# A change to a kernel

A Trainium2 kernel in raw Bass. Each change is traced through the code before it is run; then its result is given, and at the end why.

## The inputs

From the reference program:

~~~python
D_MODEL = 1024
BATCH = 1
SEQ = 256
DEPTH = 2
RET_HEADS = 4
RET_DK = 128
RET_DV = 128
FOX_HEADS = 8
FOX_DH = 64
D_FF = 2816
CHUNK = 128
Q_BLOCK = 128
ROPE_BASE = 10000.0
EPS = 1e-6
RET_QK = RET_HEADS * RET_DK
RET_V = RET_HEADS * RET_DV
FOX_W = FOX_HEADS * FOX_DH
IN_SPLITS = (RET_QK, RET_QK, RET_V, RET_V, FOX_W, FOX_W, FOX_W, FOX_HEADS, D_MODEL, D_MODEL)
IN_COLS = sum(IN_SPLITS)
GRID_W = 64
CTX_LEN = 256
HEAD_DIM = 64
A_Q_HEADS = 16
A_KV_HEADS = 4
A_GROUP = A_Q_HEADS // A_KV_HEADS
WINDOW = 128
BLOCK = 128
B_HEADS = D_MODEL // (2 * HEAD_DIM)
N_EXPERTS = 16
N_GROUPS = 4
GROUP_SIZE = N_EXPERTS // N_GROUPS
TOP_K = 2
GROUP_SCORE_K = 2
D_EXPERT = D_MODEL // 2
ROPE_THETA = 10000.0
N_A_LAYERS = (DEPTH + 1) // 2
N_B_LAYERS = DEPTH // 2
DEEPNORM_ALPHA = (2 * DEPTH) ** 0.25
DEEPNORM_BETA = (8 * DEPTH) ** -0.25
LN_EPS = 1e-6
SUBLN_EPS = 1e-5
NEG_INF = -1e30
ATTN_SCALE = HEAD_DIM ** -0.5
F32 = jnp.float32
_drawn_inputs = setup_inputs
def setup_inputs(seed=0):
    out = dict(first_inputs(seed))
    for name, value in second_inputs(seed + 1).items():
        if name != "x":
            out[name + "_2"] = value
    return out
def setup_inputs(seed=0):
    import zlib
    import numpy as np
    out = dict(_drawn_inputs(seed))
    spreads = {}
    factors = {'norm_ffn1': 3.225,
     'ret_norm': 16.758,
     'norm_ffn2': 3.668,
     'b_ada_2': 3.131,
     'sink_a_2': 56.348,
     'lambda_b_2': 6.026,
     'subln_b_2': 124.097,
     'b_forget': 3.361,
     'norm_final': 3.169}
    for name, (base, spread) in spreads.items():
        noise = np.random.default_rng([zlib.crc32(name.encode()), seed]).standard_normal(out[name].shape)
        drawn = base * np.exp(spread * noise) if base else spread * noise
        out[name] = __import__('jax').numpy.asarray(drawn.astype(out[name].dtype))
    for name, factor in factors.items():
        out[name] = (out[name] * factor).astype(out[name].dtype)
    return out
~~~

## The kernel

This version passes the check below. Parts that the changes do not touch are left out, as marked.

~~~python
from contextlib import ExitStack
import numpy as np
import concourse.bass as bass
from concourse import mybir
P = 128
D = 1024
FF = 2816
NE = 16
DE = 512
ALU = mybir.AluOpType
ACT = mybir.ActivationFunctionType
F32 = mybir.dt.float32
# ... lines 13 to 56 left out
class Count:
    def __init__(self, handle, known):
        self.handle, self.known, self.n, self.seen = handle, known, 0, {}
    def up(self, event=None, by=1):
        self.n += by
        if event is not None:
            self.also(event)
        return self.handle, by
    def also(self, event):
        assert event not in self.seen, event
        self.seen[event] = self.n
    def at(self, event):
        return self.handle, (1 if self.known is None else self.known[event])
# ... lines 70 to 73 left out
        self.e, self.met = e, {}
    def wait_ge(self, handle, value):
        if self.met.get(id(handle), 0) < value:
            self.met[id(handle)] = value
            self.e.wait_ge(handle, value)
# ... lines 79 to 86 left out
NSPLIT = 5
# ... lines 88 to 92 left out
ROW_RUNS = ("w_gate_2", "w_up_2", "w_down_2")
BEFORE = {"ffn0": None, "mix0": "ffn0", "ffn1": "mix0", "ffn2": "ffn1", "mix1": "ffn2", "ffn3": "mix1"}
def build(nc, A, out, consts, decay, known):
    with ExitStack() as ctx:
# ... lines 97 to 99 left out
        def count(name):
            counts[name] = Count(ctx.enter_context(nc.semaphore(name)), None if known is None else known[name])
            return counts[name]
        RAW = sb("RAW", [P, NRAW, 2048])
        HI = sb("HI", [P, NSPLIT, SUB], F32R)
        LO = sb("LO", [P, NSPLIT, SUB], F32R)
        FR = sb("FR", [P, 8192], F32R)
        CS = sb("CS", [P, 8, 32])
        XL = sb("XL", [P, 2, D])
        XC = sb("XC", [P, 2, D])
        HB = sb("HB", [P, 2, D])
        GB = sb("GB", [P, 2, D])
        SC = sb("SC", [P, 13700])
        CN = sb("CN", [P, sum(w for _, w in CONSTS)])
        SM = sb("SM", [P, 1340])
        CNT = sb("CNT", [P, 24], U32)
        IDX = sb("IDX", [P, 80], U32)
        ROW = sb("ROW", [P, 16], U32)
        MK = sb("MK", [P, 384], F32R)
        PS = [ctx.enter_context(nc.psum_tensor(f"PS{i}", [P, 512], F32)) for i in range(8)]
        HD = nc.dram_tensor("HD", [512, D], F32, kind="Internal").ap()
        MOD = nc.dram_tensor("MOD", [2, 2, 6144], F32, kind="Internal").ap()
        YD = nc.dram_tensor("YD", [NE * 512, D], F32, kind="Internal").ap()
        pe, act, dve, pool = (count(n) for n in ("pe_done", "act_done", "dve_done", "pool_done"))
        hi_done, lo_done = count("weight_hi_done"), count("weight_lo_done")
        raw_in = [count(f"weight_landed{i}") for i in range(NRAW)]
        first_in, const_in, ctx_in, fill_in, end_in, out_in = (count(n) for n in (
            "first_landed", "consts_landed", "ctx_landed", "fill_landed", "last_gains_landed", "out_landed"))
        bias_in, hid_in, fold_in, g1_in, g2_in = ([count(f"{n}{i}") for i in range(2)] for n in (
            "mod_bias_landed", "hidden_rows_landed", "fold_rows_landed", "attention_gate_landed", "expert_gate_landed"))
        x_in, mod_out, gain_in, hd_out, yd_out, yd_end, xg_in, yf_in, yg_in = ([count(f"{n}{i}") for i in range(2)] for n in (
            "x_landed", "mod_stored", "gain_landed", "hd_stored", "yd_stored", "yd_last_stored", "xg_landed",
            "first_results_landed", "second_results_landed"))
        more_pe, more_act, more_dve, more_gate, more_up, more_down, more_xg, more_yd = (count(f"more_{n}") for n in (
            "pe_done", "act_done", "dve_done", "gate_landed", "up_landed", "down_landed", "xg_landed", "yd_stored"))
        C, at = {}, 0
        for n, w in CONSTS:
            C[n] = CN[:, at:at + w]
            at += w
        ident = C["ident"]
        places_ = [0]
        def small(n):
            places_[0] += n
            assert places_[0] <= 1340
            return SM[:, places_[0] - n:places_[0]]
        gcol = small(48)
        bfor = [small(8) for _ in range(2)]
        sink, subln, rbias, lamb, crow = small(16), small(128), small(16), small(256), small(128)
        stat = small(512)
        ccol, csig = small(16), small(16)
        lt, l2, neglam, negsink = small(128), small(2), small(1), small(16)
        grow = SC[:, 13000:13128]
        XCF = XC[:, :, :].rearrange("p t d -> p (t d)")
        dec = XCF[:, 0:1024].rearrange("p (h b c) -> p h b c", h=4, b=2)
        rnorm = [XCF[:, 1024 + 512 * i:1536 + 512 * i] for i in range(2)]
        XTh = FR[:, 0:2048].rearrange("p (k t) -> p k t", k=8)
        XTl = FR[:, 2048:4096].rearrange("p (k t) -> p k t", k=8)
        X4h = FR[:, 0:4096].rearrange("p (k t) -> p k t", k=8)
        X4l = FR[:, 4096:8192].rearrange("p (k t) -> p k t", k=8)
        rs = [stat[:, t:t + 1] for t in range(2)]
        VX = SC[:, 10240:12288]
        def carve(*widths, at=0, limit=13700):
            pieces = []
            for w in widths:
                pieces.append(SC[:, at:at + w])
# ... lines 165 to 171 left out
        def half_of(t, v):
            return t[:, 512 * v:512 * v + 512]
# ... lines 174 to 179 left out
        def plan(name, w, k0, nk, c0, ncol, gain, whole=False):
            n, ks, mine = len(chunks), max(1, SUB // ncol), []
            chunks.append((w, k0, nk, c0, ncol, gain))
            for k in range(0, nk, ks):
                mine.append(len(parts))
                if whole:
# ... lines 186 to 192 left out
        def chunk_ap(n):
            w, k0, nk, c0, ncol, _ = chunks[n]
            a = A[w[0]]
# ... lines 196 to 210 left out
        def until(m):
            ends = [b for b in edge if b > m]
            end = min(turn_of(m) + NSPLIT, turn_of(ends[0]) if ends else len(splits))
            while end and not can_land(parts[splits[end - 1]][0], m):
                end -= 1
            return end
# ... lines 217 to 233 left out
        def hi_parts(e, q, m, most=NSPLIT):
            for _ in range(min(most, until(m) - split_hi[0])):
# ... lines 236 to 245 left out
                hi_done.also(j)
        def lo_parts(e, q, m, most=NSPLIT):
            for _ in range(min(most, until_low(m) - split_lo[0])):
# ... lines 249 to 259 left out
                lo_done.also(j)
        def load_chunks(e, q, m, end=None):
            while sent[0] < len(chunks):
                n = sent[0]
                if n == end:
# ... lines 265 to 280 left out
                e.dma_start(raw, chunk_ap(n)).then_inc(*raw_in[n % NRAW].up(by=16))
# ... lines 282 to 291 left out
        def pe_gemm(e, q, name, w, k0, nk, c0, ncol, xh, xl, tiles, banks, first, last, gain=None):
            for m in plan(name, w, k0, nk, c0, ncol, gain):
# ... lines 294 to 296 left out
                for i, t in enumerate(tiles):
                    b = banks[i]
                    if first and k == 0:
                        pe_free(q, b)
                    o = PS[b][:, 0:ncol]
                    for j in range(kk):
                        h, ll = tile(xh, t)[:, k + j, :], tile(xl, t)[:, k + j, :]
                        end = last and k + j == nk - 1
                        e.matmul(o, h, hi[:, j, :], start=first and k + j == 0, stop=False)
                        e.matmul(o, h, lo[:, j, :], start=False, stop=False)
                        x = e.matmul(o, ll, hi[:, j, :], start=False, stop=end)
                    if end:
# ... lines 309 to 311 left out
                pe.also(f"used {m}")
# ... lines 313 to 318 left out
        def pe_by_tile(e, q, name, w, c0, xh, xl, tiles, banks, ready, gain=None):
            mine = of.get(name) or [m for k0 in (0, 4) for m in plan(name, w, k0, 4, c0, 512, gain)]
            for i, t in enumerate(tiles):
                ready(t)
                pe_free(q, banks[i])
                for m in mine:
# ... lines 325 to 338 left out
                    if i == len(tiles) - 1:
                        pe.also(f"used {m}")
# ... lines 341 to 354 left out
        def every(src, n, at=0):
# ... lines 356 to 365 left out
        def sp_start(e, q):
            e.dma_start(CN[:, 0:129], consts[:, 0:129]).then_inc(*first_in.up(by=16))
            for i, n in enumerate(("norm_ffn1", "norm_mix", "norm_ffn2")):
                e.dma_start(grow[16 * i:16 * i + 16, :],
                            A[n].rearrange("l (k p) -> (l k) p", p=P)).then_inc(*first_in.up(by=16))
            for t in range(2):
                e.dma_start(XL[:, t, :], A["x"][0, t * P:t * P + P, :]).then_inc(*x_in[t].up("x", by=16))
        def spread_rows(row):
            return row.partition_broadcast(P).rearrange("p a n -> p (a n)")
        def sp_consts(e, q):
            e.dma_start(CN[:, 129:], consts[:, 129:]).then_inc(*const_in.up(by=16))
            e.dma_start(XCF[:, 0:1024], decay).then_inc(*const_in.up(by=16))
            for l in range(2):
                e.dma_start(rnorm[l], spread_rows(A["ret_norm"][l:l + 1, :])).then_inc(*const_in.up(by=16))
                e.dma_start(bfor[l], spread_rows(A["b_forget"][l:l + 1, :])).then_inc(*const_in.up(by=16))
            e.dma_start(sink, spread_rows(A["sink_a_2"][0:1, :])).then_inc(*const_in.up(by=16))
            e.dma_start(subln, spread_rows(A["subln_b_2"][0:1, :])).then_inc(*const_in.up(by=16))
            e.dma_start(rbias, spread_rows(A["router_bias_2"].rearrange("(a n) -> a n", a=1))).then_inc(
                *const_in.up(by=16))
            e.dma_start(lamb, spread_rows(A["lambda_b_2"][0].rearrange("a n -> (a n)").rearrange(
                "(a n) -> a n", a=1))).then_inc(*const_in.up(by=16))
            e.dma_start(crow[0:8, :], A["c_2"][0].rearrange("(k p) -> k p", p=P)).then_inc(*const_in.up(by=16))
            e.dma_start(crow[8:16, :], A["c_ctx_2"].rearrange("(k p) -> k p", p=P)).then_inc(
                *const_in.up("all", by=16))
# ... lines 390 to 447 left out
        def pe_ffn(e, q, f):
# ... lines 449 to 477 left out
            pe.also(f"{s} done")
        def pe_ffn_out(e, q, s, w_out, j):
# ... lines 480 to 486 left out
            for k0 in range(0, pc // P, 2):
                for m in plan(f"{s} out {j}", w_out, c0 // P + k0, 2, 0, D, None):
# ... lines 489 to 491 left out
                    first = j == 0 and k == 0
                    for t in range(2):
                        a, b = tile(gh, t)[:, k, :], tile(gl, t)[:, k, :]
                        for h in range(2):
                            if first:
                                pe_free(q, 4 + 2 * t + h)
                            o = PS[4 + 2 * t + h][:, :]
                            hh, ll = half_of(hi[:, 0, :], h), half_of(lo[:, 0, :], h)
                            e.matmul(o, a, hh, start=first, stop=False)
# ... lines 501 to 503 left out
            pe.also(f"{s} out {j}")
        def pe_ffn_end(e, q, s, w_out, c0, gh, gl):
            mine = plan(f"{s} out 5", w_out, c0 // P, 2, 0, D, None)
            for t in range(2):
                for m in mine:
# ... lines 509 to 511 left out
                    for h in range(2):
                        o, hh, ll = PS[4 + 2 * t + h][:, :], half_of(hi[:, 0, :], h), half_of(lo[:, 0, :], h)
# ... lines 514 to 520 left out
                    if t == 1:
                        pe.also(f"used {m}")
        def act_ffn(e, q, f):
            s = f"ffn{f}"
            act_norm(e, q, s)
            for j in range(7):
# ... lines 527 to 550 left out
                for _ in range(FILLS[j]):
                    r = 256 * (fill_in.n // 16)
                    q.wait_ge(*const_in.at("all"))
                    e.dma_start(YD[r:r + 256, :].rearrange("(n p) d -> p n d", p=P),
                                CN[:, 0:D].unsqueeze(1).to_broadcast([P, 2, D])).then_inc(*fill_in.up(by=16))
            if f == 3:
                fill_in.also("all")
        def dve_ffn(e, q, f):
# ... lines 559 to 583 left out
            for t in range(2):
                for h in range(2):
                    xs = half_of(XL[:, t, :], h)
# ... lines 587 to 625 left out
        def pe_ada(e, q, s, groups):
            for l, g in groups:
                b = 5
                for k in range(8):
                    for m in plan(f"ada {l}{g}{k}", ("w_ada_2", l), k, 1, 2048 * g, 2048, None, whole=True):
# ... lines 631 to 640 left out
                pe.also(f"ada {l}{g}")
                freed[b] = [(dve, f"mod {l}{g}")]
        def act_ada(e, q, s, groups, stage, stage_free):
            for i, (l, g) in enumerate(groups):
# ... lines 645 to 650 left out
                for r in range(2):
                    e.dma_start(stage[v][r:P:32, :], A["b_ada_2"][l, 2048 * g:2048 * g + 2048].rearrange(
                        "(j c) -> j c", j=4)).then_inc(*bias_in[v].up(by=16))
                bias_in[v].also(f"bias {l}{g}")
# ... lines 655 to 659 left out
                for r in range(2):
                    e.dma_start(MOD[l, r, 2048 * g:2048 * g + 2048].rearrange("(j c) -> j c", j=4),
                                stage[v][r:P:32, :]).then_inc(*mod_out[v].up(by=16))
                mod_out[v].also(f"mod {l}{g}")
# ... lines 664 to 692 left out
        m_ps = SC[:, 10752:11264]
# ... lines 694 to 698 left out
        def pe_mix(e, q, l):
# ... lines 700 to 713 left out
            def narrow():
# ... lines 715 to 724 left out
                pe.also(f"used {m}")
# ... lines 726 to 758 left out
            for h in range(5):
# ... lines 760 to 767 left out
                if h:
                    g, p = h - 1, m_p[(h - 1) % 3]
                    v0, v1 = (half_of(m_v, t)[:, P * g:P * g + P] for t in range(2))
# ... lines 771 to 791 left out
            for i in range(11):
# ... lines 793 to 826 left out
                if 0 <= i - 2 < 8:
                    for u in (2 * i - 4, 2 * i - 3):
# ... lines 829 to 832 left out
                        for j in range(1 + t):
                            at = P * ((1 + t) * (u % 2) + j)
                            x = e.matmul(PS[6 + t][:, 64 * h:64 * h + 64], m_ps[:, at:at + P],
                                         half_of(m_fv, j)[:, 64 * h:64 * h + 64], start=j == 0, stop=j == t)
# ... lines 837 to 861 left out
            pe.also(f"{s} branches")
# ... lines 863 to 873 left out
            pe.also(f"{s} done")
        def act_mix(e, q, l):
# ... lines 876 to 902 left out
            keep("rv", lambda t: half_of(m_v, t), ACT.Copy, lambda t: rs[t])
            parts_of("fv")
            keep("fv", lambda t: half_of(m_fv, t), ACT.Copy, lambda t: rs[t])
# ... lines 906 to 914 left out
            keep("rg", lambda t: half_of(m_g, t), ACT.Silu, lambda t: rs[t])
# ... lines 916 to 920 left out
            for t in range(2):
                e1, e2 = m_lf[:, 24 * t + 8:24 * t + 16], m_lf[:, 24 * t + 16:24 * t + 24]
                q.wait_ge(*dve.at(f"{s} ff one {t}"))
# ... lines 924 to 981 left out
        def dve_mix(e, q, l):
# ... lines 983 to 1030 left out
            def decay_one(t):
                z, e1 = (m_lf[:, 24 * t + 8 * i:24 * t + 8 * i + 8] for i in range(2))
                q.wait_ge(*act.at(f"{s} ff exp {t}"))
                e.tensor_scalar(e1, e1, 1.0, None, ALU.add).then_inc(*dve.up(f"{s} ff one {t}"))
# ... lines 1035 to 1071 left out
            def ret_gate(t):
# ... lines 1073 to 1078 left out
                e.tensor_tensor(m_tok[t], m_tok[t], half_of(m_g, t), ALU.mult).then_inc(*dve.up(f"{s} gated {t}"))
# ... lines 1080 to 1120 left out
            for h in range(2):
                for wo, go in (("w_o_ret", "gr"), ("w_o_fox", "gf")):
# ... lines 1123 to 1126 left out
                    for t in range(2):
                        m, y = half_of(HB[:, t, :], h), PS[bank[f"{s} {wo}{h} {t}"]][:, :]
# ... lines 1129 to 1144 left out
            for h in range(2):
                lo_parts(e, q, of[f"{s} y{h}"][0])
                for t in range(2):
                    if t:
                        parts_of(f"y{h}")
                    xs = half_of(XL[:, t, :], h)
# ... lines 1151 to 1153 left out
        def pool_mix(e, q, l):
# ... lines 1155 to 1167 left out
            for t in range(2):
# ... lines 1169 to 1172 left out
                e.tensor_tensor(half_of(m_g, t), half_of(m_g, t), rnorm[l], ALU.mult).then_inc(
# ... lines 1174 to 1187 left out
        def sp_gain(e, q, name, row, slot):
            e.dma_start(GB[:, slot, :], spread_rows(row)).then_inc(*gain_in[slot].up(name, by=16))
        def act_row(e, q, landed, event, l, which, sec, dst):
            q.wait_ge(*mod_out[side[l, sec // 2]].at(f"mod {l}{sec // 2}"))
            e.dma_start(dst, spread_rows(MOD[l, which:which + 1, 1024 * sec:1024 * sec + 1024])).then_inc(
                *landed.up(event, by=16))
        h_sc, h_sh = ([SC[:, c + 2048 * w:c + 2048 * w + 1024] for w in range(2)] for c in (4096, 5120))
        def act_ctx(e, q):
# ... lines 1196 to 1201 left out
            e.dma_start(XC[:, :, :], A["ctx_2"][0].rearrange("(t p) d -> p t d", p=P)).then_inc(
                *ctx_in.up("ctx", by=16))
# ... lines 1204 to 1286 left out
        def dve_modulate_folded(e, q, s, stats, which, dsts, G, B, free):
            for t in range(2):
# ... lines 1289 to 1291 left out
                free(t)
# ... lines 1293 to 1296 left out
        def dve_add_half(e, q, s, g, h, u, src, gate):
            xs = half_of(stream(g), h)
            e.tensor_tensor(u, src, half_of(gate, h), ALU.mult).then_inc(*dve.up(f"{s} gated {g}{h}"))
# ... lines 1300 to 1335 left out
        a_hb = [half_of(HB[:, b, :], v) for b in range(2) for v in range(2)]
        a_p = [a_p2, a_p3, *a_hb[2:], *a_hb[:2], a_p0, a_p1]
        a_pt = [[a_tok0, a_tok1], [SC[:, 12676:13188], SC[:, 13188:13700]]]
# ... lines 1339 to 1359 left out
        def pe_attn_a(e, q):
# ... lines 1361 to 1391 left out
            for i in range(n + 5):
# ... lines 1393 to 1416 left out
                if 0 <= j < n:
# ... lines 1418 to 1432 left out
                    if m % 4 == 3:
                        name = f"{s} oT {t}{m // 4}"
                        bank[name] = 6 + m // 4
                        pe.also(name)
# ... lines 1437 to 1444 left out
                elif 0 <= j < n:
                    q.wait_ge(*pool.at(f"{s} normed {2 * j + 1}"))
                    b = pe_turn(e, q, f"{s} pT {2 * j}", blocks(a_p[2 * j % 8], 2) + blocks(a_p[(2 * j + 1) % 8], 2), rot3)
                    pe.also(f"{s} pT {2 * j + 1}")
# ... lines 1449 to 1607 left out
        o_gate, o_u, o_fold = [[SC[:, 10628:11652], SC[:, 11652:12676]], [SC[:, 12676:13700]]], [o_u0, o_u1, o_u2, o_u3], [(o_f0, o_f1), (o_f2, o_f3)]
# ... lines 1609 to 1638 left out
        def dve_attn_out(e, q, l):
            s, tiles = f"o{l}", O_TILES[l]
            def gate(t, h):
                q.wait_ge(*pe.at(f"{s} p{h} {t}"))
                q.wait_ge(*g1_in[t // 2].at(f"{s} gate {t // 2}"))
                dve_add_half(e, q, s, t, h, half_of(o_u[t], h), PS[bank[f"{s} p{h} {t}"]][:, :], o_gate[l][t // 2])
# ... lines 1645 to 1699 left out
        x_g0, x_g1, x_y0, x_y1, x_f0, x_f1, x_f2, x_f3, x_s2 = carve(*[1024] * 8, 64, at=2048, limit=10628)
        x_g, x_y, x_fold = [x_g0, x_g1], [x_y0, x_y1], [(x_f0, x_f2), (SC[:, 10628:11652], SC[:, 11652:12676])]
        x_fold_t = SC[:, 12676:13700]
        x_s, x_p = ([half_of(f, b) for b in range(2)] for f in (x_f1, x_f3))
# ... lines 1704 to 1718 left out
            pe_free(q, b)
            for i in range(n):
                q.wait_ge(*dve.at(f"{s} hot {i}"))
                x = e.matmul(PS[b][:, 0:w], x_row[i], x_tid[i][:, 0:w], start=i == 0, stop=i == n - 1)
            x.then_inc(*pe.up(f"{s} tokens"))
            freed[b] = [(dve, f"{s} list")]
        def dve_places(e, q, l):
            s, NT, w = f"m{l}", X_TILES[l], 16 * X_COLS[l]
            row, col, sl = (x.rearrange("p (k t) -> p k t", k=2)[:, :, 0:NT] for x in (x_gs[:, 0:8], x_gsel[:, 0:8], x_s2[:, 4:12]))
            e.tensor_scalar(col, sl, 1.0 / P, -127.0 / 256.0, ALU.mult, ALU.add).then_inc(*dve.up())
            q.wait_ge(*dve.last())
            e.tensor_scalar(col, col, 12582912.0, None, ALU.add).then_inc(*dve.up())
            q.wait_ge(*dve.last())
            e.tensor_scalar(col, col, -12582912.0, None, ALU.add).then_inc(*dve.up())
            q.wait_ge(*dve.last())
            e.scalar_tensor_tensor(row, col, -float(P), sl, ALU.mult, ALU.add).then_inc(*dve.up())
            q.wait_ge(*dve.last())
            row, col = (x.rearrange("p (k t) -> p k t", k=2) for x in (x_gs[:, 0:8], x_gsel[:, 0:8]))
            for i in range(2 * NT):
                e.tensor_scalar(x_row[i], C["iota"], row[:, i // NT, i % NT:i % NT + 1], None, ALU.is_equal).then_inc(*dve.up())
                e.tensor_scalar(x_tid[i][:, 0:w], C["iota"][:, 0:w], col[:, i // NT, i % NT:i % NT + 1],
                                C["tid"][:, i % NT:i % NT + 1], ALU.is_equal, ALU.mult).then_inc(*dve.up(f"{s} hot {i}"))
            q.wait_ge(*pe.at(f"{s} tokens"))
            e.tensor_scalar(IDX[:, 0:NE], PS[bank[f"{s} tokens"]][:, 0:NE], EMPTY, None, ALU.add).then_inc(
                *dve.up(f"{s} index"))
        MORE = [7, 4]
# ... lines 1745 to 1750 stand in the diff
            key, col, step, top = x_y1[:, 0:n], x_y1[:, 64:72], x_y1[:, 72:88], x_y1[:, 96:104]
            same = x_y1[:, 512:512 + 8 * n].rearrange("p (i c) -> p i c", i=8)
            over = x_y1[:, 128:128 + n]
            for j in range(1, X_COLS[l]):
                e.tensor_scalar(over[:, 16 * j - 16:16 * j], cf, float(P + wide * (j - 1)), None, ALU.is_gt).then_inc(*dve.up())
            e.tensor_scalar(key, C["iota"][:, 16:16 + n], -1.0, 64.0, ALU.mult, ALU.add).then_inc(*dve.up())
            q.wait_ge(*dve.last())
            e.tensor_tensor(key, key, over, ALU.mult).then_inc(*dve.up())
            q.wait_ge(*dve.last())
            e.max(top, key).then_inc(*dve.up())
            q.wait_ge(*dve.last())
            e.tensor_scalar(col, top, -1.0, 64.0, ALU.mult, ALU.add).then_inc(*dve.up())
            e.tensor_copy(CNT[:, 0:8], top).then_inc(*dve.up())
            q.wait_ge(*dve.last())
            if l == 0:
                e.tensor_scalar(CNT[:, 16:24], col, float(P), None, ALU.mult).then_inc(*dve.up())
            else:
                e.tensor_scalar(CNT[:, 16:24], col, 64.0, 1024.0, ALU.mult, ALU.add).then_inc(*dve.up())
            for j in (2, 3):
                e.tensor_scalar(step[:, 8 * j - 16:8 * j - 8], col, 16.0 * j, 16.0, ALU.is_ge, ALU.mult).then_inc(*dve.up())
            e.tensor_tensor(same, C["iota"][:, 16:16 + n].unsqueeze(1).to_broadcast([P, 8, n]),
                            col.unsqueeze(2).to_broadcast([P, 8, n]), ALU.is_equal).then_inc(*dve.up())
            q.wait_ge(*dve.last())
            e.tensor_tensor(same, same, tokens.unsqueeze(1).to_broadcast([P, 8, n]), ALU.mult).then_inc(*dve.up())
            e.scalar_tensor_tensor(step[:, 0:8], col, -16.0, step[:, 0:8], ALU.add, ALU.subtract).then_inc(*dve.up())
            q.wait_ge(*dve.last())
            e.tensor_tensor(CNT[:, 8:16], step[:, 0:8], step[:, 8:16], ALU.subtract).then_inc(*dve.up())
            e.reduce_sum(col, same, AX).then_inc(*dve.up())
            q.wait_ge(*dve.last())
            e.tensor_scalar(IDX[:, 72:80], col, EMPTY, None, ALU.add).then_inc(*dve.up(f"{s} list"))
        def further(e, q, l, mine, one, first=None, end=None, i=0):
            n0, met = [c.n for c in mine], dict(q.met)
            with e.If(e.value_load(CNT[0:1, i:i + 1], min_val=0, max_val=64) > 0):
                if first:
                    first()
                one(i, f"m{l} more {i}", f"m{l} more {i - 1}" if i else None)
                if i + 1 < MORE[l]:
                    further(e, q, l, mine, one, i=i + 1)
                if end:
                    end()
            with e.Else():
                for c, n in zip(mine, n0):
                    if n:
                        e.wait_ge(c.handle, n)
                for c, n in zip(mine, n0):
                    if c is more_xg:
                        e.inc_swdge_sem([c.handle], [c.n - n], mode="add")
                    else:
                        e.sem_inc(c.handle, c.n - n)
            q.met = met
        def pe_further(e, q, l):
            def first():
                for b in range(8):
                    pe_free(q, b)
            def one(i, s, prev):
                q.wait_ge(*more_xg.at(f"{s} x"))
                for k, b in enumerate(every(x_g[0], 8) + every(x_g[0], 8, 4)):
                    x = e.matmul(PS[k // 4][:, P * (k % 4):P * (k % 4) + P], b, ident, start=True, stop=True,
# ... lines 1809 to 1815 stand in the diff
                    for k in range(8):
                        x = e.matmul(PS[2 + v][:, :], x_g[1][:, P * k:P * k + P],
                                     more_raw(l, 2 * v + k // 4)[:, 512 * (k % 4):512 * (k % 4) + 512], start=k == 0, stop=k == 7)
                    x.then_inc(*more_pe.up(f"{s} ab {v}"))
                q.wait_ge(*more_dve.at(f"{s} p"))
                for k, b in enumerate(every(x_p[0], 4)):
                    x = e.matmul(PS[4][:, P * k:P * k + P], b, ident, start=True, stop=True, is_transpose=True)
                x.then_inc(*more_pe.up(f"{s} pT"))
                q.wait_ge(*more_dve.at(f"{s} pT in"))
                q.wait_ge(*more_down.at(f"{s} w"))
                if prev:
                    q.wait_ge(*more_act.at(f"{prev} y in"))
                for h in range(2):
                    for k in range(4):
# ... lines 1830 to 1836 stand in the diff
                        for h in range(2):
                            c = 512 * (k % 4) + 256 * h
                            x = e.matmul(PS[2 + v][64 * h:64 * h + 64, 0:256], x_g[1][:, 64 * k:64 * k + 64],
                                         more_raw(l, 2 * v + k // 4)[:, c:c + 256], start=k == 0, stop=k == 7)
                    x.then_inc(*more_pe.up(f"{s} ab {v}"))
                q.wait_ge(*more_dve.at(f"{s} p"))
                for j in range(2):
                    x = e.matmul(PS[4][:, P * j:P * j + P], x_p[0][:, P * j:P * j + P], ident, start=True, stop=True,
                                 is_transpose=True)
                x.then_inc(*more_pe.up(f"{s} pT"))
                q.wait_ge(*more_dve.at(f"{s} pT in"))
                q.wait_ge(*more_down.at(f"{s} w"))
                if prev:
                    q.wait_ge(*more_act.at(f"{prev} y in"))
# ... lines 1851 to 1857 stand in the diff
            further(e, q, l, [more_pe], one, first)
            more_pe.also(f"m{l} all")
            q.wait_ge(*more_act.at(f"m{l} all"))
        def act_further(e, q, l):
            def first():
                q.wait_ge(*dve.at(f"m{l} p 14"))
                q.wait_ge(*yd_end[0].at(f"m{l} y 14"))
                q.wait_ge(*fill_in.at("all"))
            def one(i, s, prev):
                q.wait_ge(*more_pe.at(f"{s} ab 0"))
                w = DE // (1 + l)
                e.activation(x_s[0][:, 0:w], PS[2][:, 0:w], ACT.Silu).then_inc(*more_act.up(f"{s} silu"))
                q.wait_ge(*more_pe.at(f"{s} y"))
                q.wait_ge(*more_yd.last())
                for h in range(2 - l):
                    e.activation(half_of(x_y[0], h), PS[5 + h][:, :], ACT.Copy).then_inc(*more_act.up())
                more_act.also(f"{s} y in")
                q.wait_ge(*more_act.last())
                row = e.value_load(CNT[0:1, 16 + i:17 + i], min_val=NE * P, max_val=(X_TILES[l] * NE - 1) * P + 64 * l)
                if l == 0:
                    e.dma_start(YD[bass.ds(row, P), :], x_y[0]).then_inc(*more_yd.up(by=16))
                else:
                    for h in range(2):
                        e.dma_start(YD[bass.ds(row, 64), 512 * h:512 * h + 512],
                                    x_y[0][64 * h:64 * h + 64, 0:512]).then_inc(*more_yd.up(by=16))
            q.wait_ge(*dve.at(f"m{l} list"))
            further(e, q, l, [more_act, more_yd], one, first)
            more_act.also(f"m{l} all")
            more_yd.also(f"m{l} all")
        def dve_further(e, q, l):
            def first():
                q.wait_ge(*pe.at(f"m{l} done"))
            def one(i, s, prev):
                q.wait_ge(*more_pe.at(f"{s} xT"))
                w, wide = DE // (1 + l), X_WIDE[l]
                for h in range(2):
                    e.tensor_copy(x_g[1][:, 4 * wide * h:4 * wide * h + 4 * wide].rearrange("p (k t) -> p k t", k=4),
                                  PS[h][:, :].rearrange("p (k t) -> p k t", k=4)[:, :, P - wide:P]).then_inc(*more_dve.up())
                more_dve.also(f"{s} xT in")
                q.wait_ge(*more_pe.at(f"{s} ab 1"))
                q.wait_ge(*more_act.at(f"{s} silu"))
                e.tensor_tensor(x_p[0][:, 0:w], x_s[0][:, 0:w], PS[3][:, 0:w], ALU.mult).then_inc(*more_dve.up(f"{s} p"))
                q.wait_ge(*more_pe.at(f"{s} pT"))
                e.tensor_copy(x_p[1][:, 0:w], PS[4][:, 0:w]).then_inc(*more_dve.up(f"{s} pT in"))
            q.wait_ge(*dve.at(f"m{l} list"))
            further(e, q, l, [more_dve], one, first)
        def pool_further(e, q, l):
            def first():
                q.wait_ge(*pe.at(f"m{l} xT 141"))
            def one(i, s, prev):
                if prev:
                    q.wait_ge(*more_pe.at(f"{prev} xT"))
                e.indirect_dma_start(out=x_g[0], out_offset=None, in_=HD[:, :],
                                     in_offset=bass.IndirectOffsetOnAxis(ap=IDX[:, 72 + i:73 + i], axis=0),
                                     bounds_check=511, oob_is_err=False).then_inc(*more_xg.up(f"{s} x", by=16))
            q.wait_ge(*dve.at(f"m{l} list"))
            further(e, q, l, [more_xg], one, first)
            more_xg.also(f"m{l} all")
        def sp_further(e, q, l):
            n = parts[edge[l] - 1][0]
            def first():
                q.wait_ge(*lo_done.at(last_part(n - 2)))
            def one(i, s, prev):
                k = e.value_load(CNT[0:1, 8 + i:9 + i], min_val=0, max_val=NE - 1)
                for v, (w, landed) in enumerate((("w_gate_2", more_gate), ("w_up_2", more_up))):
                    if prev:
                        q.wait_ge(*more_pe.at(f"{prev} ab {v}"))
                    if v:
                        q.wait_ge(*lo_done.at(last_part(n)))
                    for h in range(2):
                        e.dma_start(more_raw(l, 2 * v + h).rearrange("p (k c) -> p k c", k=4),
                                    A[w][l, bass.ds(k, 1)].rearrange("e (p k) c -> p (e k) c", p=P)[
# ... lines 1930 to 1940 stand in the diff
                for landed in (more_gate, more_up, more_down):
                    q.wait_ge(*landed.last())
                q.wait_ge(*more_pe.at(f"m{l} all"))
            q.wait_ge(*dve.at(f"m{l} list"))
            further(e, q, l, [more_gate, more_up, more_down], one, first, end)
        def pe_down(e, q, name, w, xh, xl, banks):
            for k0 in (0, 2):
                for m in plan(name, w, k0, 2, 0, D, None):
                    k = k0 + parts[m][1]
                    hi, lo = halves_at(m)
                    q.wait_ge(*lo_done.at(m))
                    for h in range(2):
                        if k == 0:
                            pe_free(q, banks[h])
                        o, hh, ll = PS[banks[h]][:, :], half_of(hi[:, 0, :], h), half_of(lo[:, 0, :], h)
                        e.matmul(o, xh[:, k, :], hh, start=k == 0, stop=False)
                        e.matmul(o, xh[:, k, :], ll, start=False, stop=False)
                        x = e.matmul(o, xl[:, k, :], hh, start=False, stop=k == 3)
                        if k == 3:
                            x.then_inc(*pe.up(f"{name}{h} 0"))
                        elif h == 1:
                            x.then_inc(*pe.up())
                    pe.also(f"used {m}")
        X_FILL = [[(1, 0)], []]
        x_stage = [x_fold_t[:, 0:512], None]
        SPIN = [(6, 0, 24), (8, 6, 14)]
        def pe_moe(e, q, l, rot):
            s, NT = f"m{l}", X_TILES[l]
            m, = plan(f"{s} router", ("w_router_2",), 0, 8, 0, 16, None)
            hi, lo = halves_at(m)
            def logits(t0, t1):
                q.wait_ge(*lo_done.at(m))
                for g in range(t0, t1):
                    q.wait_ge(*dve.at(f"{s} hT {g}1 lo"))
# ... lines 1975 to 1994 left out
            pe.also(f"used {m}")
# ... lines 1996 to 2029 left out
            for i in range(NE + 1):
                if i:
                    q.wait_ge(*dve.at(f"{s} p {i - 1}"))
                    b = pe_turn(e, q, f"{s} pT {i - 1}", every(x_p[(i - 1) % 2], 4), rot)
# ... lines 2034 to 2043 left out
                if i:
                    q.wait_ge(*dve.at(f"{s} pT {i - 1} lo"))
                    yb = [pe_bank(q, f"{s} y {i - 1}{h}", rot) for h in range(2)]
                    pe_down(e, q, f"{s} y {i - 1}", ("w_down_2", l, i - 1), *x_pT[(i - 1) % 2], yb)
                    for h in range(2):
                        freed[yb[h]] = [(act, f"{s} y in {i - 1}{h}")]
            pe.also(f"{s} done")
            edge.append(len(parts))
            pe_further(e, q, l)
        def act_moe(e, q, l):
            s, NT = f"m{l}", X_TILES[l]
            if l == 1:
                for g in range(2):
                    q.wait_ge(*xg_in[g].at(f"m0 x {14 + g}"))
                q.wait_ge(*more_xg.at("m0 all"))
            for t in range(NT):
                q.wait_ge(*dve.at(f"{s} hid {t}"))
                e.dma_start(HD[t * P:t * P + P, :], HBS[t % 2]).then_inc(*hd_out[t % 2].up(f"{s} hid {t}", by=16))
# ... lines 2062 to 2086 left out
            for i in range(NE + 1):
# ... lines 2088 to 2108 left out
                if i:
# ... lines 2110 to 2112 left out
                    for h in range(2):
# ... lines 2114 to 2116 left out
                        e.activation(half_of(y, h), PS[bank[f"{s} y {i - 1}{h}"]][:, :], ACT.Copy).then_inc(
                            *act.up(f"{s} y in {i - 1}{h}"))
                    if i > NE - 2:
                        q.wait_ge(*act.last())
                        e.dma_start(YD[(i - 1) * P:i * P, :], y).then_inc(
                            *yd_end[(i - 1) % 2].up(f"{s} y {i - 1}", by=16))
            if l == 1:
                q.wait_ge(*dve.at("o1 x 1"))
                for row, slot in ((A["ln_ffn_g_2"], 1), (A["ln_ffn_b_2"], 0)):
                    e.dma_start(GB[:, slot, :], spread_rows(row[1:2, :])).then_inc(*end_in.up("gains" if slot == 0 else None, by=16))
# ... lines 2127 to 2131 left out
        def act_add_up(e, q, l, t):
# ... lines 2133 to 2135 left out
            e.activation(ya, ya, ACT.Copy, scale=x_s2[:, 12 + t:13 + t]).then_inc(*act.up(f"{s} first {t}"))
        def dve_add_results(e, q, l, t):
            s, (ya, yb) = f"m{l}", x_pair[t % 2]
            q.wait_ge(*act.at(f"{s} first {t}"))
# ... lines 2140 to 2142 left out
        def dve_add_gated(e, q, l, t, h):
            s, us = f"m{l}", half_of(x_pair[t % 2][0], h)
# ... lines 2145 to 2152 left out
        def pool_take(e, q, l, t):
            s, side = f"m{l}", slots(l)
            for k in range(2):
                if t > 1:
                    q.wait_ge(*dve.at(f"{s} added {t - 2}1"))
                e.indirect_dma_start(out=x_pair[t % 2][k], out_offset=None, in_=YD[0:X_TILES[l] * NE * P, :],
                                     in_offset=bass.IndirectOffsetOnAxis(ap=side[:, k, t:t + 1], axis=0)).then_inc(
                                         *(yg_in if k else yf_in)[t % 2].up(f"{s} y {t}", by=16))
# ... lines 2161 to 2246 left out
        def dve_weights(e, q, l):
# ... lines 2248 to 2259 left out
            dve.also(f"{s} weights")
# ... lines 2261 to 2281 left out
        def dve_moe(e, q, l):
# ... lines 2283 to 2293 left out
            if l == 1:
                q.wait_ge(*pe.at("qb hT 00"))
                q.wait_ge(*act.at("m0 first 0"))
# ... lines 2297 to 2302 left out
            for i in range(NE + 1):
# ... lines 2304 to 2309 left out
                if i < NE:
# ... lines 2311 to 2316 left out
                    e.tensor_tensor(x_p[i % 2], x_s[i % 2], PS[bank[f"{s} b {i}"]][:, :], ALU.mult).then_inc(
# ... lines 2318 to 2341 left out
        def pool_moe(e, q, l):
# ... lines 2343 to 2345 left out
            def gather(i):
# ... lines 2347 to 2349 left out
                e.indirect_dma_start(out=x_g[i % 2], out_offset=None, in_=HD[:, :],
                                     in_offset=bass.IndirectOffsetOnAxis(ap=IDX[:, i:i + 1], axis=0),
                                     bounds_check=511, oob_is_err=False).then_inc(*xg_in[i % 2].up(f"{s} x {i}", by=16))
            def scatter(i):
                q.wait_ge(*dve.at(f"{s} rows"))
                q.wait_ge(*act.at(f"{s} y in {i}1"))
                e.indirect_dma_start(out=YD[:, :], out_offset=bass.IndirectOffsetOnAxis(ap=ROW[:, i:i + 1], axis=0),
                                     in_=x_y[i % 2], in_offset=None, bounds_check=NE * 512 - 1, oob_is_err=False).then_inc(
                                         *yd_out[i % 2].up(f"{s} y {i}", by=16))
# ... lines 2359 to 2370 left out
            for i in (14, 15):
                q.wait_ge(*pe.at(f"{s} xT {i}1"))
                q.wait_ge(*yd_out[i % 2].at(f"{s} y {i - 2}"))
                q.wait_ge(*yd_end[i % 2].at(f"{s} y {i}"))
            q.wait_ge(*more_yd.at(f"{s} all"))
# ... lines 2376 to 2382 left out
        def sp_ffn_gains(e, q, l, name):
            sp_gain(e, q, f"g {name}", A["ln_ffn_g_2"][l:l + 1, :], 1)
            sp_gain(e, q, f"b {name}", A["ln_ffn_b_2"][l:l + 1, :], 0)
        def sp_attn_gains(e, q, l, name):
            sp_gain(e, q, f"g {name}", A["ln_attn_g_2"][l:l + 1, :], 1)
            sp_gain(e, q, f"b {name}", A["ln_attn_b_2"][l:l + 1, :], 0)
# ... lines 2389 to 2413 left out
        b_hid = [SC[:, 0:1024], HB[:, 0, :]]
        b_stage = [None, SC[:, 12288:12800]]
# ... lines 2416 to 2483 left out
        def act_attn_b(e, q):
# ... lines 2485 to 2498 left out
            for blk in range(6):
# ... lines 2500 to 2505 left out
                for t in b_tiles(blk):
                    src = PS[bank[f"{s} p{blk} {t}"]][:, :]
                    if blk >= 4:
                        q.wait_ge(*pe.at(f"{s} p{blk} {t}"))
                        q.wait_ge(*dve.at(f"{s} hid 3"))
                        e.activation(half_of(b_v[t], blk - 4), src, ACT.Copy).then_inc(*act.up(f"{s} v {blk}{t}"))
# ... lines 2512 to 2517 left out
            for i in range(n + 6):
                if i < n:
                    for m in range(2):
# ... lines 2521 to 2523 left out
                        e.activation(half_of(b_p[i % 3], m), PS[bank[f"{s} qk {i}{m}"]][:, :], ACT.Exp,
# ... lines 2525 to 2551 left out
        def dve_attn_b(e, q):
# ... lines 2553 to 2575 left out
            for i in range(n + 6):
# ... lines 2577 to 2581 left out
                if 0 <= i - 1 < n:
                    u = i - 1
                    s0, s1, ra = b_ss[:, 2 * u:2 * u + 1], b_ss[:, 2 * u + 1:2 * u + 2], b_ra[:, u:u + 1]
                    p0, p1 = (half_of(b_p[u % 3], m) for m in range(2))
# ... lines 2586 to 2595 left out
                if 0 <= u < n and u % 4 == 3:
                    t, hh = u // 8, u // 4 % 2
                    hb = half_of(HBS[t], hh)
# ... lines 2599 to 2606 left out
                if 0 <= u < n and u % 4 == 3:
                    t, hh = u // 8, u // 4 % 2
                    sq, ss = half_of(GB[:, t, :], hh), stat[:, 480 + 8 * t + 4 * hh:484 + 8 * t + 4 * hh]
# ... lines 2610 to 2614 left out
                if 0 <= u < n and u % 4 == 3:
                    t, hh = u // 8, u // 4 % 2
                    hb, ss = half_of(HBS[t], hh), stat[:, 480 + 8 * t + 4 * hh:484 + 8 * t + 4 * hh]
# ... lines 2618 to 2627 left out
        def pool_attn_b(e, q):
# ... lines 2629 to 2638 left out
            for t in range(2):
                for hh in range(2):
                    ss, sq, hb = (stat[:, 480 + 8 * t + 4 * hh:484 + 8 * t + 4 * hh], half_of(GB[:, t, :], hh),
                                  half_of(HBS[t], hh))
# ... lines 2643 to 2662 left out
        def sp_end(e, q):
            for t in range(2):
                q.wait_ge(*dve.at(f"m1 x {t}"))
                e.dma_start(out[0, t * P:t * P + P, :], XL[:, t, :]).then_inc(*out_in.up(by=16))
            q.wait_ge(*out_in.last())
            for c in hd_out + yd_out + yd_end:
                q.wait_ge(*c.last())
            q.wait_ge(*more_yd.at("m1 all"))
# ... lines 2671 to 2729 left out
        def _(e):
            q = Waits(e)
            sp_start(e, q)
            for l in range(2):
                sp_ffn(e, q, 2 * l)
                sp_mix(e, q, l)
                if l == 1:
                    q.wait_ge(*dve.at("mix1 x 11"))
                    sp_gain(e, q, "g_final", A["norm_final"].rearrange("(a n) -> a n", a=1), 0)
# ... lines 2739 to 2745 left out
_INS = ["x", "norm_ffn1", "w_ffn1_in", "w_ffn1_out", "norm_mix", "w_in", "b_forget", "ret_norm", "w_o_ret", "w_o_fox",
        "w_out", "norm_ffn2", "w_ffn2_in", "w_ffn2_out", "norm_final", "c_2", "ctx_2", "c_ctx_2", "w_ada_2", "b_ada_2",
        "wqkv_a_2", "wo_a_2", "sink_a_2", "wqkv_b_2", "wo_b_2", "lambda_b_2", "subln_b_2", "ln_attn_g_2",
        "ln_attn_b_2", "ln_ffn_g_2", "ln_ffn_b_2", "w_router_2", "router_bias_2", "w_gate_2", "w_up_2", "w_down_2"]
# ... lines 2750 to 2764 left out
~~~

## The check

Each version is built for the chip and then run in the instruction-level simulator with its race detector on. The run must end, and the outputs must be finite and agree with the reference within bounds. A version can fail by a data race, a semaphore race, a deadlock, NaN or inf, wrong values, a read of memory that it has not written, or a refusal by the build. The simulator fills memory that was never written with NaN and refuses most reads of bytes that still belong to an earlier tile.

## Change 1, to the kernel above

~~~diff
--- before.py
+++ after.py
@@ -1745,6 +1745,7 @@
         def more_raw(l, i):
             return RAW[:, (parts[edge[l] - 1][0] + 1 + i) % NRAW, :]
         more_w = [SC[:, 0:1024], SC[:, 1024:2048], x_y1, x_fold_t]
+        more_w1 = [[x_f0, x_f2, SC[:, 10628:11652], SC[:, 11652:12676]], more_w]
         def dve_list(e, q, l):
             s, n, wide = f"m{l}", 16 * (X_COLS[l] - 1), X_WIDE[l]
             cf, tokens = x_s2[:, 32:48], PS[bank[f"{s} tokens"]][:, 16:16 + n]
@@ -1809,7 +1810,10 @@
                                  is_transpose=True)
                 x.then_inc(*more_pe.up(f"{s} xT"))
                 q.wait_ge(*more_dve.at(f"{s} xT in"))
-                (whole if l == 0 else strips)(s, prev)
+                if l == 0:
+                    whole(s, prev)
+                else:
+                    strips(i, s, prev)
             def whole(s, prev):
                 for v, landed in enumerate((more_gate, more_up)):
                     q.wait_ge(*landed.at(f"{s} w"))
@@ -1830,7 +1834,7 @@
                         x = e.matmul(PS[5 + h][:, :], x_p[1][:, P * k:P * k + P],
                                      half_of(more_w[k], h), start=k == 0, stop=k == 3)
                 x.then_inc(*more_pe.up(f"{s} y"))
-            def strips(s, prev):
+            def strips(i, s, prev):
                 for v, landed in enumerate((more_gate, more_up)):
                     q.wait_ge(*landed.at(f"{s} w"))
                     for k in range(8):
@@ -1851,7 +1855,7 @@
                 for k in range(4):
                     c = P * (k % 2) + 64 * (k // 2)
                     for h in range(2):
-                        x = e.matmul(PS[5][64 * h:64 * h + 64, :], x_p[1][:, c:c + 64], half_of(more_w[k], h),
+                        x = e.matmul(PS[5][64 * h:64 * h + 64, :], x_p[1][:, c:c + 64], half_of(more_w1[i % 2][k], h),
                                      start=k == 0, stop=k == 3)
                 x.then_inc(*more_pe.up(f"{s} y"))
             q.wait_ge(*dve.at(f"m{l} list"))
@@ -1930,11 +1934,13 @@
                                         :, 4 * h:4 * h + 4, :]).then_inc(*landed.up(by=16))
                     landed.also(f"{s} w")
                 q.wait_ge(*dve.at(f"m{l} slots"))
-                q.wait_ge(*yd_end[1].at(f"m{l} y 15"))
-                if prev:
-                    q.wait_ge(*more_pe.at(f"{prev} y"))
+                if l == 0 or i % 2:
+                    q.wait_ge(*yd_end[1].at(f"m{l} y 15"))
+                free = i - 1 - l
+                if free >= 0:
+                    q.wait_ge(*more_pe.at(f"m{l} more {free} y"))
                 for h in range(4):
-                    e.dma_start(more_w[h], A["w_down_2"][l, bass.ds(k, 1)].rearrange(
+                    e.dma_start((more_w if l == 0 else more_w1[i % 2])[h], A["w_down_2"][l, bass.ds(k, 1)].rearrange(
                         ("e (p k) c -> p (e k) c", "e (k p) c -> p (e k) c")[l], p=P)[:, h, :]).then_inc(*more_down.up(by=16))
                 more_down.also(f"{s} w")
             def end():
~~~

### Trace

1. The hunks, in order.
 - Hunk 1 adds `more_w1`: set 0 is `x_f0`, `x_f2`, SC[10628:11652], SC[11652:12676]; set 1 is the old `more_w`.
 - Hunk 2 replaces the conditional call by an `if` that passes `i` to `strips`.
 - Hunk 3 changes the signature of `strips`.
 - Hunk 4 makes the second product of `strips` (PS[5]) read `more_w1[i % 2][k]`.
 - Hunk 5 is on the SP queue. The wait on `yd_end[1]` is skipped for l = 1 with even i, the wait on `{prev} y` becomes a wait on trip `i - 1 - l`, and the DMA target becomes `more_w1[i % 2]` for l = 1. The semaphore stays `more_down`.

2. Hunk 1, addresses. `carve(*[1024] * 8, 64, at=2048, ...)` gives x_g0 2048, x_g1 3072, x_y0 4096, x_y1 5120, x_f0 6144, x_f1 7168, x_f2 8192, x_f3 9216 and x_s2 10240 to 10304. Set 0 is therefore 6144:7168, 8192:9216, 10628:11652 and 11652:12676. Set 1 is 0:1024, 1024:2048, 5120:6144 and 12676:13700. The eight pieces are disjoint, and each is 1024 fp32 wide, as one row of `w_down_2` is.

3. Does set 0 overlap working buffers of `one`? `x_s` is the halves of x_f1 (7168:8192), `x_p` the halves of x_f3 (9216:10240), `x_g` is 2048:4096 and `x_y[0]` is 4096:5120. The list scratch is in x_y1, read by DVE before `m{l} list`. None of these lie in set 0, so the overlap question ends there.

4. Could trip 0 on l = 1 overwrite live data in set 0 now that `yd_end[1]` is skipped? That wait guards `x_y1`, the source of the y 15 store, which is in set 1 only. The other known names on set 0 are `x_fold[0] = (x_f0, x_f2)` and `x_fold[1]`, the folded rows. SP first waits on `m{l} list` and then on `dve.at(f"m{l} slots")`. The lines that read the folds and those that place the expert gate are left out, so this is not settled further; nothing printed shows a later reader of set 0 before the down load.

5. Hunks 2 and 3. `one(i, s, prev)` has `i`, and `strips(i, s, prev)` matches its new call; `whole(s, prev)` is unchanged. Both are closures defined in the same function before `further` runs. The names resolve.

6. Hunk 4, operands. `half_of(more_w1[i % 2][k], h)` is an SBUF fp32 view [128, 512], as before; the output PS[5][64h:64h+64, :] is one bank. SP writes set `i % 2` at trip i and PE reads the same index at trip i, so writer and reader agree.

7. Hunk 5, buffer reuse on l = 1. Trip 0: free = -2, set 0. Trip 1: free = -1, set 1, waiting on `yd_end[1]`. Trip 2: free = 0, waits on `m1 more 0 y`, whose matmuls read set 0. Trip 3: free = 1, waits on `m1 more 1 y`, for set 1. On l = 0, free = i - 1, which is the former `prev`. The bytes of each set are protected against overwriting.

8. The removed wait also ordered increments. Question: can the increments of trip 1 on `more_down` be outstanding with those of trip 0? Each trip issues four DMAs, `.then_inc(*more_down.up(by=16))`, so `m1 more 0 w` is 64 and `m1 more 1 w` is 128. Before the change, trip 1 waited on `m1 more 0 y`. PE raises that after `q.wait_ge(*more_down.at(f"{s} w"))`, so all 64 had arrived before any increment of trip 1 could be issued.

9. After the change, trip 1 on SP meets these waits. `more_pe.at(f"{prev} ab 0")` and `ab 1` come first; PE raises them after `landed.at(f"{s} w")` for `more_gate` and `more_up`, before its `more_down` wait. `lo_done.at(last_part(n))` and `dve.at("m1 slots")` concern other work, and `yd_end[1]` concerns a YD store. With free = -1 there is no further wait. None of these proves that the down loads of trip 0 have landed.

10. Could queue order close it, since all eight DMAs are issued from SP? The Trainium skill's DMA page says completion is not FIFO per issuing engine, and that two DMAs in flight sharing a semaphore can satisfy a wait for the first with early engine completions of the second. Values: if one engine's share of a trip 0 load is outstanding the semaphore stands at 63, and one early +1 from trip 1 makes 64. PE's wait for 64 on trip 0 then passes with bytes of set 0 still missing. Queue order does not close it.

11. Does PE's path exclude this in another way? After `ab 1` PE waits on `m1 more 0 p`, `pT in` and then `more_down` at 64. SP needs only `ab 1` (and the other waits of step 9) to go on to trip 1. Both run concurrently from `ab 1`, so trip 1 increments are unordered with PE's pending wait. The same overlap repeats at trip 2 against trip 1: SP waits on `more 0 y`, while PE waits for 128 on trip 1.

12. Do the sibling counters share the fault? `more_gate` on trip 1 waits on `more 0 ab 0`, which follows PE's wait on the whole gate load; `more_up` likewise with `ab 1`. `more_yd` is drained by `more_yd.last()`. Only `more_down` lost its protection.

13. Else branch and ending. If trip 1 is not taken, `further` waits `c.handle` to n0 before `sem_inc`, so the top-up follows trip 0's landing. `q.met = met` restores the cache, so a skipped `yd_end` wait is not falsely remembered. `end` waits on the last value of all three counters. No cycle appears: SP at trip 2 waits only on PE's trip 0, which needs only earlier loads.

14. The fault needs layer 1 to run at least two further trips (CNT[0] and CNT[1] both positive). The drawn routing is not on the page, so this is a condition rather than a certainty; a double buffer has use mainly in that case. The ranked finding is the shared `more_down` semaphore: two generations of increments outstanding against one wait. The stale weight read would be its consequence. The forecast is a semaphore race, with a pass if layer 1 takes at most one further trip.

Verdict before the run: it fails with a semaphore race (chance of passing: 23 in 100).

### Result

The version failed with a semaphore race.

~~~text
SemaphoreRace: PE (I-12678) waits for semaphore $149 more_down_landed >= 512, which can be met by SP (I-23967) (incremented it to 464), SP (I-23972) (incremented it to 480), SP (I-23977) (incremented it to 496), SP (I-23982) (incremented it to 512) and also by SP (I-23977) (incremented it to 496), SP (I-23982) (incremented it to 512), SP (I-24020) (incremented it to 528), SP (I-24025) (incremented it to 544): on hardware the wait may pass after either.
~~~

## Trying a fix

Steps 8 to 11 found this. Layer 0's seven trips leave `more_down` at 448, so 464 to 512 are `m1 more 0 w`, PE's wait; 528 and 544 belong to trip 1. SP must see each trip landed before issuing the next.

~~~diff
--- before.py
+++ after.py
@@ -1937,4 +1937,6 @@
                 if l == 0 or i % 2:
                     q.wait_ge(*yd_end[1].at(f"m{l} y 15"))
+                if prev:
+                    q.wait_ge(*more_down.at(f"{prev} w"))
                 free = i - 1 - l
                 if free >= 0:
~~~

Before trip 1 adds 528, SP now waits for 512, so its increments come after all those that PE's wait counts; the same holds for later trips. The two sets stay, and a load still need not wait for the preceding `y`. No semaphore, total or buffer changes, and SP waits only on DMAs it has issued, so no cycle appears. The remaining risk is a hidden race on set 0, whose earlier readers are partly in left-out lines. Chance of passing: 87 in 100.

The patched version passed the check.

The pass confirms that ordering trip 1's down loads after trip 0's landing closes the race; the patched version was not run on a chip. It cures the fault but keeps two trips' down loads from being in flight together. "SP must see each trip landed" is too strong: separate counters would do. A down load escapes the preceding `y` on layer 1 only. "SP waits only on DMAs it has issued" fits only the added wait.

## Why change 1 failed

A wait for a count of DMA increments is sound only if every increment it does not count is ordered after the wait or after the increments it counts. The Trainium skill's DMA page warns of two DMAs in flight on one semaphore. Before the change, the wait on `{prev} y` gave that order. A chip could be harmed: the page reports stale reads on trn2, so PE could multiply weights that have not landed.

The trace in hindsight. The trace's forecast was right, by the real cause. Steps 8 to 11 decided it: `free = -1` on trip 1 and one shared counter.

Step 8 is false in "`m1 more 0 w` is 64 and `m1 more 1 w` is 128": layer 0 leaves 448, so they are 512 and 576. The same slip makes step 10's 63 and 64 really 511 and 512, and step 11's "`more_down` at 64" really 512 and its "waits for 128 on trip 1" really 576. The mechanism survives the shift.

Step 4 rested on left-out lines about set 0, and its list of known names there is too short: `h_sc[1]`, `VX`, `m_ps`, `o_gate[0]` and `b_stage[1]` are printed and lie on some of the same bytes. The patched version still skips the `yd_end` wait on even trips of layer 1 and the simulator accepted it, which settles nothing about the chip.

Step 14's doubt is settled: the message's increments past trip 0's count show that layer 1 took a second further trip. Step 13 is false in "SP at trip 2 waits only on PE's trip 0": SP also waits there on `ab 0` and `ab 1` of trip 1 before the gate and up loads. Of SP's own loads, those need only ones issued earlier, so its finding of no cycle stands.

To carry over. When a buffer is doubled and a reuse wait moves back one trip, check whether that wait also kept two trips' DMA increments apart on one semaphore. If it did, give each in-flight buffer its own count, or issue the next trip's DMAs only after the earlier trip's full count has arrived or after the reader's wait for it has passed.
